# Redistribution of the adaLN weight-column loads over the MLP, query-projection, attention-pair and output-projection phases, with the matching wait counts

A Trainium2 kernel in raw Bass, reviewed for correctness before it was run.

## The reference

~~~python
import jax, jax.numpy as jnp
from jax import lax
import numpy as np
D_MODEL = 2048
BATCH = 1
SEQ = 256
DEPTH = 2
N_A = DEPTH // 2
N_B = DEPTH - N_A
CONV_WIDTH = 31
N_HEADS = 16
QK_NOPE_DIM = 128
QK_ROPE_DIM = 64
V_HEAD_DIM = 128
KV_LORA_RANK = 512
Q_LORA_RANK = 512
ROPE_THETA = 10000.0
Q_BLOCK = 128
D_FF = 4 * D_MODEL
EPS = 1e-6
NEG = -1e30
kernel_name = "yoco_conformer_mla_hybrid"
def rms_norm(x, g):
    xf = x.astype(jnp.float32)
    y = xf * lax.rsqrt(jnp.mean(xf * xf, axis=-1, keepdims=True) + EPS)
    return (y * g.astype(jnp.float32)).astype(x.dtype)
def layer_norm(x, g, b):
    xf = x.astype(jnp.float32)
    mu = jnp.mean(xf, axis=-1, keepdims=True)
    var = jnp.mean(jnp.square(xf - mu), axis=-1, keepdims=True)
    y = (xf - mu) * lax.rsqrt(var + EPS)
    return (y * g.astype(jnp.float32) + b.astype(jnp.float32)).astype(x.dtype)
def adaln(c, w, b, n):
    m = jax.nn.silu(c) @ w + b
    return jnp.split(m, n, axis=-1)
def modulate(h, shift, scale):
    return h * (1.0 + scale[:, None, :]) + shift[:, None, :]
def rope_tables(positions, dtype):
    inv = 1.0 / (ROPE_THETA ** (jnp.arange(0, QK_ROPE_DIM, 2, dtype=jnp.float32) / QK_ROPE_DIM))
    ang = positions.astype(jnp.float32)[..., None] * inv
    return jnp.cos(ang).astype(dtype), jnp.sin(ang).astype(dtype)
def apply_rope(x, cos, sin):
    x1, x2 = jnp.split(x, 2, axis=-1)
    return jnp.concatenate([x1 * cos - x2 * sin, x2 * cos + x1 * sin], axis=-1)
def conformer_conv(h, w_in, b_in, dw, dw_b, ln_g, ln_b, w_out, b_out):
    u = jax.nn.glu(h @ w_in + b_in, axis=-1)
    u = lax.conv_general_dilated(
        u, dw[:, None, :], window_strides=(1,), padding=[(CONV_WIDTH - 1, 0)],
        dimension_numbers=("NWC", "WIO", "NWC"), feature_group_count=D_MODEL) + dw_b
    u = jax.nn.silu(layer_norm(u, ln_g, ln_b))
    return u @ w_out + b_out
def mla_attention(q_nope, q_rope, k_nope, k_rope, v):
    b, s, h, _ = q_nope.shape
    nblk = s // Q_BLOCK
    scale = (QK_NOPE_DIM + QK_ROPE_DIM) ** -0.5
    qn = q_nope.reshape(b, nblk, Q_BLOCK, h, QK_NOPE_DIM).transpose(1, 0, 2, 3, 4)
    qr = q_rope.reshape(b, nblk, Q_BLOCK, h, QK_ROPE_DIM).transpose(1, 0, 2, 3, 4)
    key_pos = jnp.arange(s)
    def one_block(args):
        i, qn_b, qr_b = args
        sc = (jnp.einsum("bqhd,bkhd->bhqk", qn_b, k_nope)
              + jnp.einsum("bqhd,bkd->bhqk", qr_b, k_rope)).astype(jnp.float32) * scale
        q_pos = i * Q_BLOCK + jnp.arange(Q_BLOCK)
        mask = key_pos[None, :] <= q_pos[:, None]
        sc = jnp.where(mask[None, None], sc, NEG)
        p = jax.nn.softmax(sc, axis=-1).astype(v.dtype)
        return jnp.einsum("bhqk,bkhd->bqhd", p, v)
    out = lax.map(one_block, (jnp.arange(nblk), qn, qr))
    return out.transpose(1, 0, 2, 3, 4).reshape(b, s, h * V_HEAD_DIM)
def setup_inputs(seed: int = 0) -> dict:
    key = jax.random.key(seed)
    ks = iter(jax.random.split(key, 64))
    D = D_MODEL
    def nrm(shape, scale):
        return jax.random.normal(next(ks), shape, jnp.float32) * scale
    def gain(shape):
        return 1.0 + nrm(shape, 0.02)
    x = jax.random.normal(next(ks), (BATCH, SEQ, D), jnp.float32)
    c = jax.random.normal(next(ks), (BATCH, D), jnp.float32)
    positions = (jnp.arange(SEQ, dtype=jnp.int32)[None, :]
                 + jax.random.randint(next(ks), (BATCH, 1), 0, 1024, dtype=jnp.int32))
    ada_s = 0.1 * D ** -0.5
    return {
        "x": x, "c": c, "positions": positions,
        "w_ada_mix": nrm((DEPTH, D, 3 * D), ada_s), "b_ada_mix": nrm((DEPTH, 3 * D), 0.01),
        "w_ada_mlp": nrm((DEPTH, D, 3 * D), ada_s), "b_ada_mlp": nrm((DEPTH, 3 * D), 0.01),
        "g_pre_mix": gain((DEPTH, D)), "g_post_mix": gain((DEPTH, D)),
        "g_pre_mlp": gain((DEPTH, D)), "g_post_mlp": gain((DEPTH, D)),
        "conv_w_in": nrm((N_A, D, 2 * D), D ** -0.5), "conv_b_in": nrm((N_A, 2 * D), 0.01),
        "conv_dw": nrm((N_A, CONV_WIDTH, D), CONV_WIDTH ** -0.5), "conv_dw_b": nrm((N_A, D), 0.01),
        "conv_ln_g": gain((N_A, D)), "conv_ln_b": nrm((N_A, D), 0.01),
        "conv_w_out": nrm((N_A, D, D), D ** -0.5), "conv_b_out": nrm((N_A, D), 0.01),
        "w_ada_kv": nrm((D, 2 * D), ada_s), "b_ada_kv": nrm((2 * D,), 0.01), "g_kv": gain((D,)),
        "w_dkv": nrm((D, KV_LORA_RANK), D ** -0.5), "g_ckv": gain((KV_LORA_RANK,)),
        "w_kr": nrm((D, QK_ROPE_DIM), D ** -0.5),
        "w_uk": nrm((KV_LORA_RANK, N_HEADS * QK_NOPE_DIM), KV_LORA_RANK ** -0.5),
        "w_uv": nrm((KV_LORA_RANK, N_HEADS * V_HEAD_DIM), KV_LORA_RANK ** -0.5),
        "w_dq": nrm((N_B, D, Q_LORA_RANK), D ** -0.5), "g_cq": gain((N_B, Q_LORA_RANK)),
        "w_uq": nrm((N_B, Q_LORA_RANK, N_HEADS * (QK_NOPE_DIM + QK_ROPE_DIM)), Q_LORA_RANK ** -0.5),
        "w_o": nrm((N_B, N_HEADS * V_HEAD_DIM, D), (N_HEADS * V_HEAD_DIM) ** -0.5),
        "mlp_w_up": nrm((DEPTH, D, D_FF), D ** -0.5),
        "mlp_w_down": nrm((DEPTH, D_FF, D), D_FF ** -0.5),
    }
def reference(x, c, positions,
              w_ada_mix, b_ada_mix, w_ada_mlp, b_ada_mlp,
              g_pre_mix, g_post_mix, g_pre_mlp, g_post_mlp,
              conv_w_in, conv_b_in, conv_dw, conv_dw_b, conv_ln_g, conv_ln_b, conv_w_out, conv_b_out,
              w_ada_kv, b_ada_kv, g_kv,
              w_dkv, g_ckv, w_kr, w_uk, w_uv,
              w_dq, g_cq, w_uq, w_o,
              mlp_w_up, mlp_w_down):
    b, s, _ = x.shape
    cos, sin = rope_tables(positions, x.dtype)
    h = x
    k_nope = k_rope = v = None
    for l in range(DEPTH):
        shift, scale, gate = adaln(c, w_ada_mix[l], b_ada_mix[l], 3)
        hn = modulate(rms_norm(h, g_pre_mix[l]), shift, scale)
        if l < N_A:
            y = conformer_conv(hn, conv_w_in[l], conv_b_in[l], conv_dw[l], conv_dw_b[l],
                               conv_ln_g[l], conv_ln_b[l], conv_w_out[l], conv_b_out[l])
        else:
            j = l - N_A
            if j == 0:
                kv_shift, kv_scale = adaln(c, w_ada_kv, b_ada_kv, 2)
                kvn = modulate(rms_norm(h, g_kv), kv_shift, kv_scale)
                c_kv = rms_norm(kvn @ w_dkv, g_ckv)
                k_nope = (c_kv @ w_uk).reshape(b, s, N_HEADS, QK_NOPE_DIM)
                v = (c_kv @ w_uv).reshape(b, s, N_HEADS, V_HEAD_DIM)
                k_rope = apply_rope(kvn @ w_kr, cos, sin)
            c_q = rms_norm(hn @ w_dq[j], g_cq[j])
            q = (c_q @ w_uq[j]).reshape(b, s, N_HEADS, QK_NOPE_DIM + QK_ROPE_DIM)
            q_nope = q[..., :QK_NOPE_DIM]
            q_rope = apply_rope(q[..., QK_NOPE_DIM:], cos[:, :, None, :], sin[:, :, None, :])
            y = mla_attention(q_nope, q_rope, k_nope, k_rope, v) @ w_o[j]
        h = h + gate[:, None, :] * rms_norm(y, g_post_mix[l])
        shift, scale, gate = adaln(c, w_ada_mlp[l], b_ada_mlp[l], 3)
        hn = modulate(rms_norm(h, g_pre_mlp[l]), shift, scale)
        y = jnp.square(jax.nn.relu(hn @ mlp_w_up[l])) @ mlp_w_down[l]
        h = h + gate[:, None, :] * rms_norm(y, g_post_mlp[l])
    return h
_drawn_inputs = setup_inputs
def setup_inputs(seed=0):
    import zlib
    import numpy as np
    out = dict(_drawn_inputs(seed))
    spreads = {}
    factors = {'b_ada_mix': 3.95,
     'b_ada_mlp': 4.01,
     'g_pre_mix': 8.0,
     'g_post_mix': 8.0,
     'g_pre_mlp': 8.0,
     'g_post_mlp': 8.0,
     'conv_b_in': 8.0,
     'conv_dw_b': 8.0,
     'conv_ln_g': 8.0,
     'conv_ln_b': 8.0,
     'conv_b_out': 8.0,
     'b_ada_kv': 8.0,
     'g_kv': 8.0,
     'g_ckv': 8.0,
     'g_cq': 8.0}
    for name, (base, spread) in spreads.items():
        noise = np.random.default_rng([zlib.crc32(name.encode()), seed]).standard_normal(out[name].shape)
        drawn = base * np.exp(spread * noise) if base else spread * noise
        out[name] = __import__('jax').numpy.asarray(drawn.astype(out[name].dtype))
    for name, factor in factors.items():
        out[name] = (out[name] * factor).astype(out[name].dtype)
    return out
~~~

## The kernel before

This version passed the check below.

Parts that the change does not touch are left out, as marked.

~~~python
from collections import namedtuple
from contextlib import ExitStack
import concourse.bass as bass
import numpy as np
from concourse import mybir
P = 128
D = 2048
T = 256
NT = D // P
WIDTH = 31
HEADS, NOPE, ROPE, VDIM, RANK = 16, 128, 64, 128, 512
RT = RANK // P
FF = 4 * D
CHUNKS = FF // D
THETA = 10000.0
EPS = 1e-6
SCALE = float(NOPE + ROPE) ** -0.5
NEG = -1e30
PIECE = 2048
GT = 4
GP = NT // 4
G_OUT, G_MLP0 = 0, 4
G_DQ = G_MLP0 + 2 * GT * CHUNKS
G_KR, G_DKV, G_WO = G_DQ + 1, G_DQ + 2, G_DQ + 3
G_MLP1 = G_WO + 4
N_IN, N_OUT, N_MLP0 = 0, 32, 48
N_DQ = N_MLP0 + 8 * GP * CHUNKS
N_KR = N_DQ + GP
N_DKV = N_KR + 1
N_PAIR = N_DKV + GP
N_WO = N_PAIR + HEADS
N_MLP1 = N_WO + 4 * GP
N_ALL = N_MLP1 + 8 * GP * CHUNKS
M_MIX0, M_MLP0, M_KV, M_MIX1, M_MLP1 = 0, 48, 96, 128, 176
M_ALL = 224
IN_GROUPS = 2 * NT // GT
START_GROUPS = 4
PE_TAPS = 14
A_START, A_CONV, A_UP, A_DOWN = 32, 4, 2, 4
A_IN, A_OUT, A_M0 = 32, 64, 80
A_DKV = A_M0 + GT * CHUNKS * (A_UP + A_DOWN)
A_PAIR = A_DKV + 4
A_WO = A_PAIR + 16
A_WO_GROUP = 3
A_M1 = A_WO + 4 * A_WO_GROUP
C_BADA = 0
C_PREMIX, C_POSTMIX, C_PREMLP, C_POSTMLP = 224, 256, 288, 320
C_CONV = 352
CONV = GT + 2 * (WIDTH + 1)
C_LNG = C_CONV + IN_GROUPS * CONV
C_LNB, C_BOUT, C_GKV = C_LNG + 16, C_LNG + 32, C_LNG + 48
C_GCKV, C_GCQ = C_LNG + 64, C_LNG + 68
C_ALL = C_LNG + 72
K_INV, K_SIGN, K_IDENT, K_MASK = 0, 1, 2, 130
K_ALL = K_MASK + 3 * P
S_H0, S_MU, S_VAR, S_Y0, S_H1, S_Y1, S_H2, S_CQ, S_CKV, S_Y2, S_H3, S_Y3 = range(12)
SQUARES = [4, 0, 4, 4, 4, 4, 4, 1, 1, 4, 4, 4]
BATCHES = [4, 1, 4, 1, 4, 1, 4, 1, 1, 1, 4, 1]
PARTIALS = [0, 0, 0, 3, 0, 3, 0, 0, 0, 3, 0, 3]
Pos = namedtuple("Pos", "static loops")
def at_loop(n, *loops):
    return Pos(n, tuple(x for x in loops if x[1] is not None))
def fixed(n):
    return Pos(n, ())
def ahead(p, k):
    return Pos(p.static + k, p.loops)
def value(p, plus=0, times=1):
    n = times * (p.static + plus)
# ... lines 69 to 76 left out
def trunk(nc, x_t, c, pos, cols_d, consts_d, w_stream, ada_stream, out_t):
    f32, f32r, i32 = mybir.dt.float32, mybir.dt.float32r, mybir.dt.int32
    ALU, ACT, AX = mybir.AluOpType, mybir.ActivationFunctionType, mybir.AxisListType
    ctx = ExitStack()
    with ctx:
        def sb(name, shape, dt=f32):
            return ctx.enter_context(nc.sbuf_tensor(name, shape, dt))
        def sem(name):
            return ctx.enter_context(nc.semaphore(name))
        h = sb("h", [P, NT, T])
        with (nc.sbuf_tensor("diag0", [P, 2, PE_TAPS, P], f32) as diag0, nc.sbuf_tensor("xn_end", [P, NT * T * 2 - 2 * PE_TAPS * P], f32),
              nc.sbuf_tensor("xf", [P, NT, T], f32) as xf, nc.sbuf_tensor("diag1", [P, 2, PE_TAPS, P], f32) as diag1):
# ... lines 89 to 104 left out
        token_diag = sb("token_diag", [P, 2, P])
        mod = sb("mod", [P, M_ALL])
        mod_step = sb("mod_step", [P, 8])
        cols = sb("cols", [P, C_ALL])
# ... lines 109 to 122 left out
        ps = ctx.enter_context(nc.psum_tensor("ps", [P, 8, 512], f32))
# ... lines 124 to 136 left out
        ada_loaded = [sem(f"ada_loaded{s}") for s in range(2)]
        ada_used = sem("ada_used")
        mod_kept = sem("mod_kept")
        c_ready = sem("c_ready")
        hi_ready = sem("hi_ready")
# ... lines 142 to 193 left out
        wide_bank = {S_H0: 7, S_MU: 7, S_VAR: 7, S_CQ: 6, S_CKV: 6}
        for y_sum, h_sum, g_next in ((S_Y0, S_H1, G_MLP0), (S_Y1, S_H2, G_DQ), (S_Y2, S_H3, G_MLP1), (S_Y3, None, G_MLP1 + 8 * CHUNKS)):
            sum_bank[y_sum], wide_bank[y_sum] = banks_of(g_next), banks_of(g_next) + 1
            if h_sum is not None:
                sum_bank[h_sum], wide_bank[h_sum] = banks_of(g_next - 1), banks_of(g_next - 1) + 1
        LAST_OF = {G_MLP0: S_Y0, G_DQ: S_Y1, G_MLP1: S_Y2, G_MLP1 + 8 * CHUNKS: S_Y3}
# ... lines 200 to 203 left out
        def product_end(g):
            return GP * (START_GROUPS - 1) + g + 1 if g < START_GROUPS else GP * (g + 1)
        TAP_BANKS = (4, 5, 7, 4, 5, 7, 0, 2)
        def group_order(pieces, adas, lead=2):
            out = []
            for k in range(pieces):
# ... lines 210 to 212 left out
            return out
        def run_order(order, p, a, do_w, do_a):
            for kind, k in order:
                if kind == "w":
                    if p.loops or p.static + k < N_ALL:
                        do_w(ahead(p, k))
                else:
                    do_a(ahead(a, k))
        def looped(eng, count, body):
            body(None)
            with eng.Fori(1, count) as i:
                body(i)
        def mlp(eng, group, g0, n0, a0, ups, downs, u0):
            per = 4 * (ups + downs)
            def two(kind, c, i, u):
                off, a_off, adas = (0, 0, ups) if kind == "up" else (4, 4 * ups, downs)
                for j in range(2):
                    k = off + j
                    group(kind, at_loop(g0 + k, (8, c), (2, i)), at_loop(n0 + GP * k, (8 * GP, c), (2 * GP, i)),
                          at_loop(a0 + a_off + adas * j, (per, c), (2 * adas, i)), adas, at_loop(j, (2, i)), u, None)
            with eng.Fori(0, CHUNKS - 1) as c:
                with eng.Fori(0, 2) as i:
                    two("up", c, i, at_loop(u0, (4, c)))
                with eng.Fori(0, 2) as i:
                    two("down", c, i, at_loop(u0, (4, c)))
            k = CHUNKS - 1
            g0, n0, a0, u = g0 + 8 * k, n0 + 8 * GP * k, a0 + per * k, fixed(u0 + 4 * k)
            with eng.Fori(0, 2) as i:
                two("up", None, i, u)
            for k in range(4):
                group("down", fixed(g0 + 4 + k), fixed(n0 + GP * (4 + k)), fixed(a0 + 4 * ups + downs * k), downs, fixed(k), u, k)
        block = ctx.enter_context(nc.Block())
        @block.sync
        def _(sp):
            def load_w(p):
                s, n = p.static % 4, p.static
                if not p.loops and n < 4:
                    sp.wait_ge(ada_used, n + 3)
                elif n - 4 < N_OUT:
                    sp.wait_ge(native_used, value(p, -3))
                else:
                    sp.wait_ge(lo_ready, value(p, -3 - N_OUT, 2))
                sp.dma_start(raw[:, s, :], w_stream[value(p)]).then_inc(w_loaded[s], 16)
            def load_a(a):
                s = a.static % 2
                sp.wait_ge(ada_used, value(a, -1))
                sp.dma_start(ada[:, s, :], ada_stream[value(a)]).then_inc(ada_loaded[s], 16)
            def load_start(a):
                if 2 <= a < 6:
                    sp.dma_start(raw[:, a - 2, :], ada_stream[a]).then_inc(w_loaded[a - 2], 16)
                else:
                    if a >= 6:
                        sp.wait_ge(ada_used, a - 5 if a < 8 else a - 1)
                    sp.dma_start(ada[:, a % 2, :], ada_stream[a]).then_inc(ada_loaded[a % 2], 16)
            sp.dma_start(cb[:, :], c.rearrange("(o n) -> o n", o=1).broadcast_to([P, D])).then_inc(c_loaded, 16)
            sp.dma_start(cols[:, :], cols_d).then_inc(small_loaded, 16)
            sp.dma_start(consts[:, :], consts_d).then_inc(small_loaded, 16)
            sp.dma_start(posi[:, :], pos.rearrange("(o n) -> o n", o=1).broadcast_to([P, T])).then_inc(small_loaded, 16)
            for q in range(5):
                for k in range(8):
                    if q < 4:
                        load_start(8 * q + k)
                        if q == 0 and k % 2:
                            sp.dma_start(h[:, 2 * k - 2:2 * k + 2, :], x_t[:, 2 * k - 2:2 * k + 2, :]).then_inc(h_loaded[k // 2], 16)
                    if q and k % 2:
                        load_w(fixed(4 * (q - 1) + k // 2))
            def group(kind, g, n, a, per, t, u, q):
                run_order(group_order(GP, per), n, a, load_w, load_a)
            for k in range(IN_GROUPS):
                order = [x for x in group_order(GP, A_CONV, 0) if x[0] == "a" or k < IN_GROUPS - START_GROUPS]
                run_order(order, fixed(N_IN + GP * (START_GROUPS + k)), fixed(A_IN + A_CONV * k), load_w, load_a)
            load_w(fixed(N_OUT))
            load_w(fixed(N_OUT + 1))
            for k in range(4):
                group("out", None, fixed(N_OUT + GP * k), fixed(A_OUT + A_CONV * k), A_CONV, fixed(k), None, k)
            mlp(sp, group, G_MLP0, N_MLP0, A_M0, A_UP, A_DOWN, 0)
            run_order(group_order(GP, 0), fixed(N_DQ), None, load_w, load_a)
            run_order(group_order(1, 0), fixed(N_KR), None, load_w, load_a)
            run_order(group_order(GP, 4), fixed(N_DKV), fixed(A_DKV), load_w, load_a)
            def pairs(i, off):
                for k in range(2):
                    run_order(group_order(2, 2), at_loop(N_PAIR + 4 * off + 2 * k, (4, i)), at_loop(A_PAIR + 4 * off + 2 * k, (4, i)), load_w, load_a)
            looped(sp, 3, lambda i: pairs(i, 0))
            pairs(None, 3)
            for k in range(4):
                group("wo", None, fixed(N_WO + GP * k), fixed(A_WO + A_WO_GROUP * k), A_WO_GROUP, fixed(k), None, k)
            mlp(sp, group, G_MLP1, N_MLP1, A_M1, 1, 0, 16)
            for q in range(4):
                sp.wait_ge(h_ready, 12 + q + 1)
                sp.dma_start(out_t[:, 4 * q:4 * q + 4, :], h[:, 4 * q:4 * q + 4, :]).then_inc(stored, 16)
            sp.wait_ge(stored, 64)
        @block.scalar
        def _(act):
            def split_hi(p):
                s, d = p.static % 4, p.static % 2
                act.wait_ge(w_loaded[s], value(turn(p, 4), 2, 16))
                for half in range(2):
                    at = slice(half * PIECE // 2, (half + 1) * PIECE // 2)
                    wait(act, split_used, value(p, -N_OUT, 2) - 3 + half)
                    act.activation(wsp[:, d, 0, at], raw[:, s, at], ACT.Copy).then_inc(hi_ready, 1)
            def halves(g, n, b, tiles=4, pieces=GP):
                act.wait_ge(split_used, value(n, pieces - N_OUT, 2))
                wait(act, summed, value(g))
                act.activation(s1[:, 0:tiles, :], ps[:, b:b + tiles, T:2 * T], ACT.Copy).then_inc(low_copied, 1)
            def quarter(buf, q):
                return buf[:, 4 * q:4 * q + 4, :]
            def square_y(k, q, g):
# ... lines 320 to 322 left out
                act.wait_ge(squares, before(SQUARES, k) + q + 1)
                act.wait_ge(gates_ready, {S_Y0: 1, S_Y1: 2, S_Y2: 3, S_Y3: 4}[k])
                for t in range(4 * q, 4 * q + 4):
                    last = act.activation(y[:, t, :], y[:, t, :], ACT.Copy, scale=co_g[:, t:t + 1])
                last.then_inc(y_scaled, 1)
            def group(kind, g, n, a, per, t, u, q):
                run_order(group_order(GP, 0), n, a, split_hi, None)
                halves(g, n, 4 * (g.static % 2))
                if kind == "up":
# ... lines 332 to 360 left out
            def diagonals(g):
                wait(act, pe_taps, g - 1)
                for t in range(2):
                    for w in range(PE_TAPS):
                        c0 = C_CONV + CONV * g + GT + t * (WIDTH + 1) + w
                        made = act.activation(diag[g % 2][:, t, w, :], ident, ACT.Copy, scale=cols[:, c0:c0 + 1])
                made.then_inc(diag_ready, 1)
# ... lines 368 to 401 left out
            for k in range(4):
                group("out", fixed(G_OUT + k), fixed(N_OUT + GP * k), None, 0, None, None, k)
            def post_and_pre(ky, kh, r, outs):
                take_root(ky, D)
# ... lines 406 to 412 left out
            post_and_pre(S_Y0, S_H1, 0, [(xn, co_b, 0)])
            mlp(act, group, G_MLP0, N_MLP0, A_M0, A_UP, A_DOWN, 0)
            post_and_pre(S_Y1, S_H2, 1, [(hid, co_b2, 4)])
            split_hi(fixed(N_DQ + 2))
            split_hi(fixed(N_DQ + 3))
            shifted(xn, co_b, 8)
# ... lines 419 to 440 left out
            def evac_proj(p):
                b = p.static % 2
                act.wait_ge(split_used, value(p, 1, 4) + 2 * (N_PAIR - N_OUT))
                act.wait_ge(x_ready, 18)
                wait(act, scores, value(p))
                act.activation(kn, ps[:, 0, :].rearrange("p (j n) -> p j n", j=2), ACT.Copy)
                wait(act, o_done, value(p, -1))
                act.activation(vv[:, b], ps[:, 1, :].rearrange("p (j n) -> p j n", j=2), ACT.Copy).then_inc(kv_copied, 1)
            def pair(p, n, more):
                for k in range(2):
                    split_hi(ahead(n, 2 + k))
# ... lines 452 to 465 left out
            evac_proj(fixed(0))
            looped(act, 3, lambda i: [pair(at_loop(k, (2, i)), at_loop(N_PAIR + 2 * k, (4, i)), True) for k in range(2)])
            pair(fixed(6), fixed(N_PAIR + 12), True)
            pair(fixed(7), fixed(N_PAIR + 14), False)
            load_root_table()
            for k in range(4):
                group("wo", fixed(G_WO + k), fixed(N_WO + GP * k), None, 0, None, None, k)
            post_and_pre(S_Y2, S_H3, 2, [(xn, co_b, 14)])
            mlp(act, group, G_MLP1, N_MLP1, A_M1, 1, 0, 16)
            post_and_pre(S_Y3, None, 3, [])
        @block.vector
        def _(ve):
# ... lines 478 to 481 left out
            def settled():
                ve.wait_ge(step_done, steps[0])
            def split_lo(p):
                s, d = p.static % 4, p.static % 2
                for half in range(2):
# ... lines 487 to 489 left out
            def mod_column(a):
                if not a.loops:
                    return mod[:, a.static:a.static + 1]
                return mod_step[:, a.static % 8:a.static % 8 + 1]
            def keep_mod(a, per):
                if a.loops and per:
                    ve.wait_ge(ada_used, value(a, per))
                    for k in range(per):
                        c0 = (a.static + k) % 8
                        last = ve.tensor_copy(mod[:, bass.ds(value(a, k), 1)], mod_step[:, c0:c0 + 1])
                    last.then_inc(mod_kept, 1)
            def reduce_ada(a):
                s = a.static % 2
                ve.wait_ge(ada_loaded[s], value(turn(ahead(a, -4), 2), 1, 16))
                ve.tensor_tensor_reduce(out=ada[:, s, :], in0=ada[:, s, :], in1=cb[:, :], scale=1.0, scalar=0.0,
                                        op0=ALU.mult, op1=ALU.add, accum_out=mod_column(a)).then_inc(ada_used, 1)
            def add_halves(g, b):
                ve.wait_ge(low_copied, value(g, 1))
# ... lines 508 to 513 left out
            def group(kind, g, n, a, per, t, u, q):
                order = group_order(GP, per)
                if q == 0:
                    gate_gain(LAST_OF[g.static + 4])
                if q:
                    run_order(order[:2], n, a, split_lo, reduce_ada)
                    sum_quarter(LAST_OF[g.static - q + 4], q - 1)
                    order = order[2:]
                run_order(order, n, a, split_lo, reduce_ada)
                keep_mod(a, per)
                add_halves(g, 4 * (g.static % 2))
                at = bass.ds(value(t, 0, 4), 4)
# ... lines 526 to 539 left out
                ve.wait_ge(hid_ready, done + 1)
            def quarter(buf, q):
                return buf[:, 4 * q:4 * q + 4, :]
            def spread(k, mean=False):
                ve.wait_ge(col_ready, k + 1)
                wait(ve, wide_ready, k)
                if not mean:
                    step(ve.reciprocal(inv[:, :], col[:, :]))
                    settled()
                for u in range(2):
                    last = ve.tensor_scalar(token_diag[:, u, :], ident, (col if mean else inv)[:, u:u + 1], None, ALU.mult)
                last.then_inc(diag_set, 1)
                ve.wait_ge(wide_ready, k + 1)
            def wide(k, n=4):
                return ps[:, wide_bank[k]:wide_bank[k] + 1, 0:T].broadcast_to([P, n, T])
            def scale_shift(ca, cb_, m, gain):
                step(ve.tensor_tensor(cb_[:, :], mod[:, m:m + NT], cols[:, C_BADA + m:C_BADA + m + NT], ALU.add))
                step(ve.tensor_tensor(ca[:, :], mod[:, m + NT:m + 2 * NT], cols[:, C_BADA + m + NT:C_BADA + m + 2 * NT], ALU.add))
                settled()
                step(ve.scalar_tensor_tensor(ca[:, :], ca[:, :], 1.0, cols[:, gain:gain + NT], ALU.add, ALU.mult))
                settled()
            def gate_gain(k):
                m, gain, used, kept = {
                    S_Y0: (M_MIX0 + 32, C_POSTMIX, A_OUT, 0), S_Y1: (M_MLP0 + 32, C_POSTMLP, A_M0 + 16, 28),
                    S_Y2: (M_MIX1 + 32, C_POSTMIX + NT, A_DKV, 28), S_Y3: (M_MLP1 + 32, C_POSTMLP + NT, M_ALL, 48)}[k]
                ve.wait_ge(ada_used, used)
                wait(ve, mod_kept, kept)
                step(ve.tensor_tensor(co_g[:, :], mod[:, m:m + NT], cols[:, C_BADA + m:C_BADA + m + NT], ALU.add))
                settled()
                ve.tensor_tensor(co_g[:, :], co_g[:, :], cols[:, gain:gain + NT], ALU.mult).then_inc(gates_ready, 1)
            def times_gain(ca, r):
                wait(ve, h_ready, 4 * r)
                for t in range(NT):
                    last = ve.tensor_scalar(y[:, t, :], h[:, t, :], ca[:, t:t + 1], None, ALU.mult)
                step(last)
            def modulated(k, dst, cb_, i):
                settled()
                def times(q):
                    ve.tensor_tensor(quarter(y, q), quarter(y, q), wide(k), ALU.mult).then_inc(xf_ready, 1)
                times(0)
                for q in range(4):
                    if q < 3:
                        times(q + 1)
                    ve.wait_ge(xhi, i + q + 1)
                    for t in range(4 * q, 4 * q + 4):
                        last = ve.scalar_tensor_tensor(dst[:, t, 1, :], y[:, t, :], cb_[:, t:t + 1], dst[:, t, 0, :].bitcast(f32),
                                                       ALU.add, ALU.subtract)
                    last.then_inc(x_ready, 1)
            def residual(k, r):
# ... lines 589 to 624 left out
            for q in range(4):
                for a in range(8 * q, 8 * q + 8):
# ... lines 627 to 633 left out
                    ve.tensor_tensor_reduce(out=buf, in0=buf, in1=cb[:, :], scale=1.0, scalar=0.0,
                                            op0=ALU.mult, op1=ALU.add, accum_out=mod[:, m:m + 1]).then_inc(ada_used, 1)
                if q == 0:
                    spread(S_H0)
                    for k in range(4):
                        ve.tensor_tensor(quarter(y, k), quarter(h, k), wide(S_H0), ALU.mult).then_inc(start_normed, 1)
                ve.wait_ge(ada_used, 8 * q + 8)
                at = slice(4 * q, 4 * q + 4)
                shift, scale = slice(M_MIX0 + 4 * q, M_MIX0 + 4 * q + 4), slice(M_MIX0 + NT + 4 * q, M_MIX0 + NT + 4 * q + 4)
# ... lines 643 to 649 left out
            OWN = 2 * (WIDTH - PE_TAPS)
# ... lines 651 to 664 left out
            def add_taps(g):
                for k in range(A_CONV // 2):
                    reduce_ada(fixed(A_IN + A_CONV * g + k))
                if g >= 4:
                    finish_conv(g - 4)
                    ve.wait_ge(conv_done, g - 3)
                ve.wait_ge(u_ready, g + 1)
                for w in range(PE_TAPS, WIDTH):
                    if w == (PE_TAPS + WIDTH) // 2:
                        for k in range(A_CONV // 2, A_CONV):
                            reduce_ada(fixed(A_IN + A_CONV * g + k))
                    for t in range(2):
                        acc, u = accumulator(g)[:, t, :], ubuf[:, g % 4, t, w:w + T]
                        c0 = C_CONV + CONV * g + GT + t * (WIDTH + 1)
                        if w == PE_TAPS:
                            ve.tensor_scalar(acc, u, cols[:, c0 + w:c0 + w + 1], cols[:, c0 + WIDTH:c0 + WIDTH + 1],
# ... lines 681 to 684 left out
            for kind, g in ("g0", "g1", "g2", "g3", "t0", "g4", "t1", "t2", "t3", "g5", "t4", "g6", "t5", "g7", "t6", "t7"):
                (gated if kind == "g" else add_taps)(int(g))
            split_lo(fixed(N_OUT))
            for g in range(IN_GROUPS - 4, IN_GROUPS):
                finish_conv(g)
            split_lo(fixed(N_OUT + 1))
            ve.wait_ge(conv_done, IN_GROUPS)
            spread(S_MU, mean=True)
            for q in range(4):
                ve.tensor_tensor(quarter(y, q), quarter(y, q), wide(S_MU), ALU.subtract).then_inc(centred, 1)
            spread(S_VAR)
            for q in range(4):
                ve.tensor_tensor(quarter(y, q), quarter(y, q), wide(S_VAR), ALU.mult).then_inc(scaled, 1)
            for q in range(4):
                ve.wait_ge(xhi, q + 1)
                ve.tensor_tensor(hid[:, 4 * q:4 * q + 4, 1, :], quarter(y, q), hid[:, 4 * q:4 * q + 4, 0, :].bitcast(f32),
                                 ALU.subtract).then_inc(x_ready, 1)
            for k in range(4):
                group("out", fixed(G_OUT + k), fixed(N_OUT + GP * k), fixed(A_OUT + A_CONV * k), A_CONV, fixed(k), None, k)
            def clear_y():
                step(ve.memset(y[:, :, :], 0.0))
                settled()
            ve.wait_ge(evac_done, G_MLP0)
            ve.wait_ge(ada_used, A_M0)
            scale_shift(co_a, co_b, M_MLP0, C_PREMLP)
            residual(S_Y0, 0)
            times_gain(co_a, 1)
            spread(S_H1)
            modulated(S_H1, xn, co_b, 4)
            ve.wait_ge(x_ready, 8)
            clear_y()
            mlp(ve, group, G_MLP0, N_MLP0, A_M0, A_UP, A_DOWN, 0)
            ve.wait_ge(evac_done, G_DQ)
            ve.wait_ge(ada_used, A_DKV)
            scale_shift(co_a2, co_b2, M_MIX1, C_PREMIX + NT)
            scale_shift(co_a, co_b, M_KV, C_GKV)
            residual(S_Y1, 1)
            times_gain(co_a2, 2)
            spread(S_H2)
            modulated(S_H2, hid, co_b2, 8)
            split_lo(fixed(N_DQ + 2))
            ve.wait_ge(x_ready, 12)
            times_gain(co_a, 2)
            split_lo(fixed(N_DQ + 3))
            modulated(S_H2, xn, co_b, 12)
            split_lo(fixed(N_DQ + 4))
            split_lo(fixed(N_DQ + 5))
            def rank_sum(g, i):
                add_halves(fixed(g), banks_of(g))
                ve.wait_ge(x_ready, 16)
                ve.tensor_copy(quarter(y, 2 * i), s0[:, :, :]).then_inc(evac_done, 1)
            def rank_norm(k, i, gain, dst):
                spread(k)
                step(ve.tensor_tensor(quarter(y, 2 * i), quarter(y, 2 * i), wide(k), ALU.mult))
                settled()
                for t in range(RT):
                    last = ve.tensor_scalar(y[:, 8 * i + t, :], y[:, 8 * i + t, :], cols[:, gain + t:gain + t + 1], None, ALU.mult)
                last.then_inc(xf_ready, 1)
                ve.wait_ge(xhi, 16 + i + 1)
                ve.tensor_tensor(dst[:, :, 1, :], quarter(y, 2 * i), dst[:, :, 0, :].bitcast(f32), ALU.subtract).then_inc(x_ready, 1)
            rank_sum(G_DQ, 0)
            split_lo(fixed(N_KR + 2))
            b = banks_of(G_KR)
            ve.wait_ge(low_copied, G_KR + 1)
            ve.wait_ge(evac_done, G_KR)
            ve.tensor_tensor(s0[:, 0, :], ps[:, b, 0:T], s1[:, 0, :], ALU.add).then_inc(summed, 1)
            ve.wait_ge(summed, G_KR + 1)
            step(ve.tensor_tensor(s2[0:ROPE, 0, :], s0[0:ROPE, 0, :], table[0:ROPE, :], ALU.mult))
            step(ve.tensor_tensor(s2[0:ROPE, 1, :], s0[ROPE:P, 0, :], table[ROPE:P, :], ALU.mult))
            settled()
            ve.tensor_tensor(krope[:, :], s2[0:ROPE, 0, :], s2[0:ROPE, 1, :], ALU.add).then_inc(evac_done, 1)
            split_lo(fixed(N_DKV + 2))
            rank_norm(S_CQ, 0, C_GCQ, cq)
            reduce_ada(fixed(A_DKV))
            reduce_ada(fixed(A_DKV + 1))
            split_lo(fixed(N_DKV + 3))
            reduce_ada(fixed(A_DKV + 2))
            reduce_ada(fixed(A_DKV + 3))
            split_lo(fixed(N_DKV + 4))
            split_lo(fixed(N_DKV + 5))
            rank_sum(G_DKV, 1)
            rank_norm(S_CKV, 1, C_GCKV, ckv)
            def evac_proj(p):
                ve.wait_ge(split_used, value(p, 1, 4) + 2 * (N_PAIR - N_OUT))
                wait(ve, scores, value(p))
                ve.tensor_copy(qn, ps[:, 2, :].rearrange("p (j n) -> p j n", j=2))
                tab = table[:, :].rearrange("p (o n) -> p o n", o=1).broadcast_to([P, 2, T])
                both = ps[:, 3, :].rearrange("p (j n) -> p j n", j=2)
                wait(ve, q_ready, value(p))
                ve.tensor_tensor(s2[0:ROPE, 0:2, :], both[0:ROPE], tab[0:ROPE], ALU.mult).then_inc(q_step, 1)
                ve.tensor_tensor(s2[0:ROPE, 2:4, :], both[ROPE:P], tab[ROPE:P], ALU.mult).then_inc(q_step, 1)
                ve.wait_ge(q_step, value(p, 1, 2))
                ve.tensor_tensor(qr, s2[0:ROPE, 0:2, :], s2[0:ROPE, 2:4, :], ALU.add).then_inc(q_ready, 1)
            def pair(p, n, a, more):
                run_order(group_order(2, 2), n, a, split_lo, reduce_ada)
                keep_mod(a, 2)
                ve.wait_ge(scores, value(p, 1))
                wait(ve, turned, value(p))
                ve.tensor_tensor(pr, ps[:, 4:6, 0:3 * P], mask.broadcast_to([P, 2, 3 * P]), ALU.add).then_inc(masked, 1)
                ve.wait_ge(masked, value(p, 1))
                ve.tensor_reduce(stat[:, 0, :, 0], pr[:, :, 0:P], AX.X, ALU.max)
                ve.tensor_reduce(stat[:, 0, :, 1], pr[:, :, P:3 * P], AX.X, ALU.max).then_inc(maxed, 1)
                ve.wait_ge(maxed, value(p, 0, 2) + 1)
                ve.tensor_scalar(stat[:, 0, :, :], stat[:, 0, :, :], -SCALE, None, ALU.mult).then_inc(maxed, 1)
                ve.wait_ge(exps, value(p, 1))
                ve.reciprocal(stat[:, 2, :, :], stat[:, 1, :, :]).then_inc(prob_step, 1)
                ve.wait_ge(prob_step, value(p, 0, 2) + 1)
                for j in range(2):
                    for t in range(2):
                        lo, hi = (0, P) if t == 0 else (P, 3 * P)
                        last = ve.tensor_scalar(pr[:, j, lo:hi], pr[:, j, lo:hi], stat[:, 2, j, t:t + 1], None, ALU.mult)
                last.then_inc(prob_step, 1)
                if more:
                    evac_proj(ahead(p, 1))
                ve.wait_ge(o_hi, value(p, 1))
                at = bass.ds(value(p, 0, 2), 2)
                ve.tensor_tensor(hid[:, at, 1, :], ps[:, 4, :].rearrange("p (j n) -> p j n", j=2), hid[:, at, 0, :].bitcast(f32),
                                 ALU.subtract).then_inc(o_ready, 1)
            evac_proj(fixed(0))
            looped(ve, 3, lambda i: [pair(at_loop(k, (2, i)), at_loop(N_PAIR + 2 * k, (4, i)), at_loop(A_PAIR + 2 * k, (4, i)), True)
                                     for k in range(2)])
            pair(fixed(6), fixed(N_PAIR + 12), fixed(A_PAIR + 12), True)
            pair(fixed(7), fixed(N_PAIR + 14), fixed(A_PAIR + 14), False)
            for k in range(4):
                group("wo", fixed(G_WO + k), fixed(N_WO + GP * k), fixed(A_WO + A_WO_GROUP * k), A_WO_GROUP, fixed(k), None, k)
            ve.wait_ge(evac_done, G_MLP1)
            ve.wait_ge(ada_used, A_M1)
            ve.wait_ge(mod_kept, 32)
            scale_shift(co_a, co_b, M_MLP1, C_PREMLP + NT)
            residual(S_Y2, 2)
            times_gain(co_a, 3)
            spread(S_H3)
            modulated(S_H3, xn, co_b, 18)
            ve.wait_ge(x_ready, 22)
            clear_y()
            mlp(ve, group, G_MLP1, N_MLP1, A_M1, 1, 0, 16)
            ve.wait_ge(evac_done, G_MLP1 + 8 * CHUNKS)
            residual(S_Y3, 3)
        @block.tensor
        def _(pe):
            def product(g, n, src, ready, at, between=None):
                b = 4 * (g.static % 2)
                wait(pe, summed, value(g, -1))
                for j in range(GP):
                    if between and j in between:
                        between[j]()
                    if ready is not None:
                        pe.wait_ge(ready, at + j + 1)
                    d = (n.static + j) % 2
                    for k in range(4):
                        if k % 2 == 0:
                            pe.wait_ge(lo_ready, value(n, j - N_OUT, 2) + k // 2 + 1)
                        for o in range(GT):
                            at_w = slice((k * GT + o) * P, (k * GT + o + 1) * P)
                            kt = 4 * j + k
                            first, end = kt == 0, kt == NT - 1
                            def high():
                                return pe.matmul(ps[:, b + o, :], wsp[:, d, 0, at_w], src[:, kt, :, :].rearrange("p a n -> p (a n)"), start=first, stop=end)
                            def low():
                                return pe.matmul(ps[:, b + o, 0:T], wsp[:, d, 1, at_w], src[:, kt, 0, :], start=False, stop=False)
                            if first:
                                high()
# ... lines 847 to 852 left out
            def over_partitions(k, src, first, end):
                for u in range(2):
                    last = pe.matmul(ps[:, sum_bank[k], u:u + 1], src[:, P * u:P * u + P], ones[:, 0:1],
                                     start=first and u == 0, stop=end and u == 1, skip_group_check=True)
                return last
            def spread(k):
                pe.wait_ge(diag_set, k + 1)
                for u in range(2):
                    last = pe.matmul(ps[:, wide_bank[k], P * u:P * u + P], ones[:, :], token_diag[:, u, :], start=True, stop=True)
                last.then_inc(wide_ready, 1)
            def sum_y(k, g):
                pe.wait_ge(summed, g)
                pe.wait_ge(partial, before(PARTIALS, k + 1))
                for q in range(3):
                    over_partitions(k, s2[:, q, :], q == 0, False)
                pe.wait_ge(squares, before(SQUARES, k + 1))
                for t in range(4):
                    last = over_partitions(k, s3[:, t, :], False, t == 3)
                last.then_inc(total, 1)
                spread(k)
# ... lines 873 to 886 left out
            def unsplit(g, n, j):
                s = n % 4
                pe.wait_ge(w_loaded[s], 16 * (n // 4 + 2))
                for k in range(4):
                    for o in range(GT):
                        kt, at_w = 4 * j + k, slice((k * GT + o) * P, (k * GT + o + 1) * P)
                        last = pe.matmul(ps[:, in_bank(g) + o // 2, T * (o % 2):T * (o % 2) + T], raw[:, s, at_w], xf[:, kt, :],
                                         start=kt == 0 and o % 2 == 0, stop=kt == NT - 1 and o % 2 == 1, skip_group_check=True)
                last.then_inc(native_used, 1)
            for j in range(GP):
                pe.wait_ge(xin_ready, j + 1)
                for g in range(START_GROUPS):
# ... lines 899 to 901 left out
            def in_product(g):
                pe.wait_ge(u_ready, {4: 1, 5: 2, 6: 5, 7: 6}[g])
                for j in range(GP):
                    unsplit(g, GP * g + j, j)
            def add_taps(g):
                pe.wait_ge(diag_ready, g + 1)
# ... lines 908 to 926 left out
            for k in range(4):
                product(fixed(G_OUT + k), fixed(N_OUT + GP * k), hid, x_ready, 0)
            sum_y(S_Y0, G_MLP0 - 1)
            sum_quarters(S_H1)
            mlp(pe, group, G_MLP0, N_MLP0, A_M0, A_UP, A_DOWN, 0)
            sum_y(S_Y1, G_DQ - 1)
            sum_quarters(S_H2)
# ... lines 934 to 1016 left out
            project_kv(fixed(0), fixed(N_PAIR))
            def pair(p, n, more):
                score(p)
                if more:
# ... lines 1021 to 1025 left out
            pair(fixed(7), None, False)
            pe.wait_ge(o_ready, HEADS // 2)
            for k in range(4):
                product(fixed(G_WO + k), fixed(N_WO + GP * k), hid, None, 0)
# ... lines 1030 to 1084 left out
def _constants():
    k = np.zeros((P, K_ALL), np.float32)
    inv = 1.0 / (np.float32(THETA) ** (np.arange(0, ROPE, 2, dtype=np.float32) / np.float32(ROPE)))
    k[:, K_INV] = np.tile(inv.astype(np.float32), 4)
# ... lines 1089 to 1094 left out
def kernel(**inputs):
# ... lines 1096 to 1109 left out
    args = [nc.dram_tensor(n, v.shape, mybir.dt.from_np(v.dtype), kind="ExternalInput").ap() for n, v in arrays.items()]
    out = nc.dram_tensor("out_t", (P, NT, T), mybir.dt.float32, kind="ExternalOutput").ap()
# ... lines 1112 to 1116 left out
~~~

## The change

The change evens out the stream of 224 adaLN weight blocks against the main weight stream. The first MLP's down groups carry three blocks instead of four, the query-down projection takes four, each attention pair takes three instead of two, and each `wo` group takes four instead of three. The mix gate of the second layer is now finished during attention, so its consumer waits for `A_WO` instead of `A_DKV`. The waits on `ada_used` and `mod_kept` are moved to suit.

~~~diff
--- before.py
+++ after.py
@@ -35,14 +35,15 @@
 M_ALL = 224
 IN_GROUPS = 2 * NT // GT
 START_GROUPS = 4
 PE_TAPS = 14
-A_START, A_CONV, A_UP, A_DOWN = 32, 4, 2, 4
+A_START, A_CONV, A_UP, A_DOWN = 32, 4, 2, 3
 A_IN, A_OUT, A_M0 = 32, 64, 80
-A_DKV = A_M0 + GT * CHUNKS * (A_UP + A_DOWN)
+A_DQ = A_M0 + GT * CHUNKS * (A_UP + A_DOWN)
+A_DKV = A_DQ + 4
 A_PAIR = A_DKV + 4
-A_WO = A_PAIR + 16
-A_WO_GROUP = 3
+A_PER_PAIR, A_WO_GROUP = 3, 4
+A_WO = A_PAIR + A_PER_PAIR * HEADS // 2
 A_M1 = A_WO + 4 * A_WO_GROUP
 C_BADA = 0
 C_PREMIX, C_POSTMIX, C_PREMLP, C_POSTMLP = 224, 256, 288, 320
 C_CONV = 352
@@ -285,14 +286,15 @@
             load_w(fixed(N_OUT + 1))
             for k in range(4):
                 group("out", None, fixed(N_OUT + GP * k), fixed(A_OUT + A_CONV * k), A_CONV, fixed(k), None, k)
             mlp(sp, group, G_MLP0, N_MLP0, A_M0, A_UP, A_DOWN, 0)
-            run_order(group_order(GP, 0), fixed(N_DQ), None, load_w, load_a)
+            run_order(group_order(GP, 4), fixed(N_DQ), fixed(A_DQ), load_w, load_a)
             run_order(group_order(1, 0), fixed(N_KR), None, load_w, load_a)
             run_order(group_order(GP, 4), fixed(N_DKV), fixed(A_DKV), load_w, load_a)
             def pairs(i, off):
                 for k in range(2):
-                    run_order(group_order(2, 2), at_loop(N_PAIR + 4 * off + 2 * k, (4, i)), at_loop(A_PAIR + 4 * off + 2 * k, (4, i)), load_w, load_a)
+                    run_order(group_order(2, A_PER_PAIR), at_loop(N_PAIR + 4 * off + 2 * k, (4, i)),
+                              at_loop(A_PAIR + A_PER_PAIR * (2 * off + k), (2 * A_PER_PAIR, i)), load_w, load_a)
             looped(sp, 3, lambda i: pairs(i, 0))
             pairs(None, 3)
             for k in range(4):
                 group("wo", None, fixed(N_WO + GP * k), fixed(A_WO + A_WO_GROUP * k), A_WO_GROUP, fixed(k), None, k)
@@ -560,9 +562,9 @@
                 settled()
             def gate_gain(k):
                 m, gain, used, kept = {
                     S_Y0: (M_MIX0 + 32, C_POSTMIX, A_OUT, 0), S_Y1: (M_MLP0 + 32, C_POSTMLP, A_M0 + 16, 28),
-                    S_Y2: (M_MIX1 + 32, C_POSTMIX + NT, A_DKV, 28), S_Y3: (M_MLP1 + 32, C_POSTMLP + NT, M_ALL, 48)}[k]
+                    S_Y2: (M_MIX1 + 32, C_POSTMIX + NT, A_WO, 34), S_Y3: (M_MLP1 + 32, C_POSTMLP + NT, M_ALL, 34 + 14)}[k]
                 ve.wait_ge(ada_used, used)
                 wait(ve, mod_kept, kept)
                 step(ve.tensor_tensor(co_g[:, :], mod[:, m:m + NT], cols[:, C_BADA + m:C_BADA + m + NT], ALU.add))
                 settled()
@@ -714,19 +716,23 @@
             ve.wait_ge(x_ready, 8)
             clear_y()
             mlp(ve, group, G_MLP0, N_MLP0, A_M0, A_UP, A_DOWN, 0)
             ve.wait_ge(evac_done, G_DQ)
-            ve.wait_ge(ada_used, A_DKV)
+            ve.wait_ge(ada_used, A_DQ)
             scale_shift(co_a2, co_b2, M_MIX1, C_PREMIX + NT)
             scale_shift(co_a, co_b, M_KV, C_GKV)
             residual(S_Y1, 1)
             times_gain(co_a2, 2)
             spread(S_H2)
             modulated(S_H2, hid, co_b2, 8)
             split_lo(fixed(N_DQ + 2))
+            reduce_ada(fixed(A_DQ))
+            reduce_ada(fixed(A_DQ + 1))
             ve.wait_ge(x_ready, 12)
             times_gain(co_a, 2)
             split_lo(fixed(N_DQ + 3))
+            reduce_ada(fixed(A_DQ + 2))
+            reduce_ada(fixed(A_DQ + 3))
             modulated(S_H2, xn, co_b, 12)
             split_lo(fixed(N_DQ + 4))
             split_lo(fixed(N_DQ + 5))
             def rank_sum(g, i):
@@ -775,10 +781,10 @@
                 ve.tensor_tensor(s2[0:ROPE, 2:4, :], both[ROPE:P], tab[ROPE:P], ALU.mult).then_inc(q_step, 1)
                 ve.wait_ge(q_step, value(p, 1, 2))
                 ve.tensor_tensor(qr, s2[0:ROPE, 0:2, :], s2[0:ROPE, 2:4, :], ALU.add).then_inc(q_ready, 1)
             def pair(p, n, a, more):
-                run_order(group_order(2, 2), n, a, split_lo, reduce_ada)
-                keep_mod(a, 2)
+                run_order(group_order(2, A_PER_PAIR), n, a, split_lo, reduce_ada)
+                keep_mod(a, A_PER_PAIR)
                 ve.wait_ge(scores, value(p, 1))
                 wait(ve, turned, value(p))
                 ve.tensor_tensor(pr, ps[:, 4:6, 0:3 * P], mask.broadcast_to([P, 2, 3 * P]), ALU.add).then_inc(masked, 1)
                 ve.wait_ge(masked, value(p, 1))
@@ -800,17 +806,17 @@
                 at = bass.ds(value(p, 0, 2), 2)
                 ve.tensor_tensor(hid[:, at, 1, :], ps[:, 4, :].rearrange("p (j n) -> p j n", j=2), hid[:, at, 0, :].bitcast(f32),
                                  ALU.subtract).then_inc(o_ready, 1)
             evac_proj(fixed(0))
-            looped(ve, 3, lambda i: [pair(at_loop(k, (2, i)), at_loop(N_PAIR + 2 * k, (4, i)), at_loop(A_PAIR + 2 * k, (4, i)), True)
+            looped(ve, 3, lambda i: [pair(at_loop(k, (2, i)), at_loop(N_PAIR + 2 * k, (4, i)), at_loop(A_PAIR + A_PER_PAIR * k, (2 * A_PER_PAIR, i)), True)
                                      for k in range(2)])
-            pair(fixed(6), fixed(N_PAIR + 12), fixed(A_PAIR + 12), True)
-            pair(fixed(7), fixed(N_PAIR + 14), fixed(A_PAIR + 14), False)
+            pair(fixed(6), fixed(N_PAIR + 12), fixed(A_PAIR + 6 * A_PER_PAIR), True)
+            pair(fixed(7), fixed(N_PAIR + 14), fixed(A_PAIR + 7 * A_PER_PAIR), False)
             for k in range(4):
                 group("wo", fixed(G_WO + k), fixed(N_WO + GP * k), fixed(A_WO + A_WO_GROUP * k), A_WO_GROUP, fixed(k), None, k)
             ve.wait_ge(evac_done, G_MLP1)
             ve.wait_ge(ada_used, A_M1)
-            ve.wait_ge(mod_kept, 32)
+            ve.wait_ge(mod_kept, 34)
             scale_shift(co_a, co_b, M_MLP1, C_PREMLP + NT)
             residual(S_Y2, 2)
             times_gain(co_a, 3)
             spread(S_H3)
~~~

## The check

The check is the build for the chip, then a run in the instruction-level simulator with its race detector on. The run must end, and the outputs must be finite and agree with the reference within bounds. The ways it can end:

A. it passes
B. a data race: two accesses to the same memory (SBUF, PSUM or DRAM) that nothing orders, a PSUM bank conflict among them
C. a semaphore race: a wait that different increments can meet, or an increment or clear that is not ordered with a wait and can change what the wait sees
D. deadlock or hang: instructions wait on each other for ever, whether the build finds the cycle, the simulator stops, or the run times out
E. NaN or inf turns up in an output or on the way
F. wrong values: finite, but they differ from the reference by more than the check allows
G. a read of memory that was never written or still holds another tile's data, or an access out of bounds
H. the build refuses the kernel: no space, an operand or instruction that the hardware rules do not allow, or a check of the builder such as low-precision accumulation
I. the chip stops the program with an error

## The review, before the run

**Totals.** `A_DQ` = 80 + 16·5 = 160, `A_DKV` = 164, `A_PAIR` = 168, `A_WO` = 168 + 24 = 192, and `A_M1` = 192 + 16 = 208. The last MLP adds 16, which gives 224 = `M_ALL`. Every block is still loaded and reduced once, in the same order on the sync and vector queues.

**Ada slots.** The slot is `a.static % 2`, so loop strides must be even. They are 20 for `c`, 4 and 6 for `i` in the first MLP, 4 for `c` and 2 for `i` in the last, and 6 for pairs. `turn(..., 2)` divides all of them exactly. The second pair starts at 171, odd in both streams. `load_a` waits `ada_used >= a-1`, which protects the slot. Safe.

**`mod_step` columns.** The down groups use 88..90 and 91..93, columns 0..2 and 3..5. Pairs use 168..170 and 171..173, the same columns. `keep_mod` uses the same `% 8` and waits `ada_used` before it copies. Reuse stays on the vector queue, as before, behind its own wait for `summed` after a group's copies or for `masked` after a pair's. Safe.

**DQ phase.** Sync now interleaves four `load_a` calls with `N_DQ+2..5`. Vector reduces `A_DQ`, `A_DQ+1` after `split_lo(N_DQ+2)` and the other two after `split_lo(N_DQ+3)`. `load_a(A_DQ+2)` needs only the reduction of `A_DQ`. `load_w(N_DQ+4)` and `load_w(N_DQ+5)` need low splits of pieces `N_DQ` and `N_DQ+1`, finished earlier under the two-piece lead. No cycle.

**Modulation reads before attention.** `scale_shift` for `M_MIX1` reads columns 128..159 and for `M_KV` 96..127. `ada_used >= 160` and the earlier `mod_kept >= 28` cover both. Safe.

**Second mix gate.** It reads columns 160..175. DQ and DKV write 160..167 directly, pairs 0 and 1 write 168..173 directly, and pair 2 supplies 174 and 175 through `mod_step`. Waiting for `A_WO` = 192 is satisfiable: 168 + 8·3 = 192 reductions precede `wo`. For the `mod_kept` wait, 29 would be enough.

**`mod_kept` counts: least trust.** `keep_mod` increments once per call, through `last.then_inc(mod_kept, 1)`, and only `if a.loops and per`. The number of blocks per call does not matter.

- First MLP: three trips of the `c` loop, each with 4 up and 4 down groups, give 24. The last chunk's up loop gives 4. Its down groups use `fixed(...)` and give none. Total 28.
- Pairs: `looped(ve, 3, ...)` first runs `body(None)`. There `at_loop` drops the `None` loop, so pairs 0 and 1 give no increment. `eng.Fori(1, count)` runs i = 1, 2 with two pairs each and gives 4. Pairs 6 and 7 are fixed. Total 32.
- Last MLP: 3·4 + 4 up groups give 16; down groups have `per` = 0. Total 48.

The old code had exactly 28, 32 and 48. Changing `keep_mod(a, 2)` to `keep_mod(a, A_PER_PAIR)` adds copies but no increments.

The new waits ask for 34, in `S_Y2: (M_MIX1 + 32, C_POSTMIX + NT, A_WO, 34)` and `ve.wait_ge(mod_kept, 34)`. That is 28 + 6, as if all three passes of `looped` kept columns. The expression `34 + 14` still comes to the right 48, which hides the error in the split.

`gate_gain(S_Y2)` runs at `q == 0` of the first `wo` group, before that group's splits and reductions. The vector queue stands at 32 and waits for 34. The only code shown that increments `mod_kept` is `keep_mod`, on that same queue, and its next call that increments lies in the last MLP behind this wait. Vector stops for ever. The tensor engine then lacks `lo_ready` for the `wo` pieces, sync stalls behind it, and the final stores never happen.

**Other suspicions.** `group_order(2, 3)` is a new shape in partly hidden code, but `group_order(GP, 3)` and other uneven shapes were used before. No tile, PSUM bank, dtype or matmul changes. The largest dynamic `mod` column in the looped chunks of the first MLP is 139, in bounds.

Chances: A 4, B 2, C 1, D 90, E 0, F 1, G 1, H 1, I 0.

Forecast: D.

## The result

The version deadlocked.

~~~text
DeadlockException: Deadlock detected!
simulate(): machine quiescent with 52 timeline(s) still parked — deadlock:
  core 0 I-1060: parked on SemWait { wait: SyncWait { sync_type: semaphore, id: 112, ant_name: Some("ada_used"), wait_mode: sem_ge_imm, wait_value: Some(193), wait_reg: None }, receive_overhead_ns: 0 }
  core 0 I-11402: parked on DeviceAcquire { device: Engine { engine: PE, component: WAIT_STAGE }, role: OTHER, parts: DeviceParts { mask: 65535, mode: 0 } }
  core 0 I-11402: parked on SemWait { wait: SyncWait { sync_type: semaphore, id: 116, ant_name: Some("lo_ready"), wait_mode: sem_ge_imm, wait_value: Some(343), wait_reg: None }, receive_overhead_ns: 29 }
  core 0 I-11403: parked on DeviceAcquire { device: Engine { engine: PE, component: WAIT_STAGE }, role: OTHER, parts: DeviceParts { mask: 65535, mode: 0 } }
  core 0 I-11404: parked on DeviceAcquire { device: Engine { engine: PE, component: WAIT_STAGE }, role: OTHER, parts: DeviceParts { mask: 65535, mode: 0 } }
  core 0 I-11405: parked on DeviceAcquire { device: Engine { engine: PE, component: WAIT_STAGE }, role: OTHER, parts: DeviceParts { mask: 65535, mode: 0 } }
  core 0 I-11406: parked on DeviceAcquire { device: Engine { engine: PE, component: WAIT_STAGE }, role: OTHER, parts: DeviceParts { mask: 65535, mode: 0 } }
  core 0 I-11407: parked on DeviceAcquire { device: Engine { engine: PE, component: WAIT_STAGE }, role: OTHER, parts: DeviceParts { mask: 65535, mode: 0 } }
  core 0 I-11408: parked on DeviceAcquire { device: Engine { engine: PE, component: WAIT_STAGE }, role: OTHER, parts: DeviceParts { mask: 65535, mode: 0 } }
  core 0 I-11409: parked on DeviceAcquire { device: Engine { engine: PE, component: WAIT_STAGE }, role: OTHER, parts: DeviceParts { mask: 65535, mode: 0 } }
  core 0 I-11417: parked on DeviceAcquire { device: Engine { engine: PE, component: WAIT_STAGE }, role: OTHER, parts: DevicePa
~~~

## The repair

A later version passed the same check. Against the failing version:

~~~diff
--- before.py
+++ after.py
@@ -557,19 +557,19 @@
             def scale_shift(ca, cb_, m, gain):
                 step(ve.tensor_tensor(cb_[:, :], mod[:, m:m + NT], cols[:, C_BADA + m:C_BADA + m + NT], ALU.add))
                 step(ve.tensor_tensor(ca[:, :], mod[:, m + NT:m + 2 * NT], cols[:, C_BADA + m + NT:C_BADA + m + 2 * NT], ALU.add))
                 settled()
                 step(ve.scalar_tensor_tensor(ca[:, :], ca[:, :], 1.0, cols[:, gain:gain + NT], ALU.add, ALU.mult))
                 settled()
             def gate_gain(k):
                 m, gain, used, kept = {
                     S_Y0: (M_MIX0 + 32, C_POSTMIX, A_OUT, 0), S_Y1: (M_MLP0 + 32, C_POSTMLP, A_M0 + 16, 28),
-                    S_Y2: (M_MIX1 + 32, C_POSTMIX + NT, A_WO, 34), S_Y3: (M_MLP1 + 32, C_POSTMLP + NT, M_ALL, 34 + 14)}[k]
+                    S_Y2: (M_MIX1 + 32, C_POSTMIX + NT, A_WO, 32), S_Y3: (M_MLP1 + 32, C_POSTMLP + NT, M_ALL, 48)}[k]
                 ve.wait_ge(ada_used, used)
                 wait(ve, mod_kept, kept)
                 step(ve.tensor_tensor(co_g[:, :], mod[:, m:m + NT], cols[:, C_BADA + m:C_BADA + m + NT], ALU.add))
                 settled()
                 ve.tensor_tensor(co_g[:, :], co_g[:, :], cols[:, gain:gain + NT], ALU.mult).then_inc(gates_ready, 1)
             def times_gain(ca, r):
                 wait(ve, h_ready, 4 * r)
                 for t in range(NT):
                     last = ve.tensor_scalar(y[:, t, :], h[:, t, :], ca[:, t:t + 1], None, ALU.mult)
@@ -809,19 +809,19 @@
             evac_proj(fixed(0))
             looped(ve, 3, lambda i: [pair(at_loop(k, (2, i)), at_loop(N_PAIR + 2 * k, (4, i)), at_loop(A_PAIR + A_PER_PAIR * k, (2 * A_PER_PAIR, i)), True)
                                      for k in range(2)])
             pair(fixed(6), fixed(N_PAIR + 12), fixed(A_PAIR + 6 * A_PER_PAIR), True)
             pair(fixed(7), fixed(N_PAIR + 14), fixed(A_PAIR + 7 * A_PER_PAIR), False)
             for k in range(4):
                 group("wo", fixed(G_WO + k), fixed(N_WO + GP * k), fixed(A_WO + A_WO_GROUP * k), A_WO_GROUP, fixed(k), None, k)
             ve.wait_ge(evac_done, G_MLP1)
             ve.wait_ge(ada_used, A_M1)
-            ve.wait_ge(mod_kept, 34)
+            ve.wait_ge(mod_kept, 32)
             scale_shift(co_a, co_b, M_MLP1, C_PREMLP + NT)
             residual(S_Y2, 2)
             times_gain(co_a, 3)
             spread(S_H3)
             modulated(S_H3, xn, co_b, 18)
             ve.wait_ge(x_ready, 22)
             clear_y()
             mlp(ve, group, G_MLP1, N_MLP1, A_M1, 1, 0, 16)
             ve.wait_ge(evac_done, G_MLP1 + 8 * CHUNKS)
~~~

## Which parts matter

Each of these was run through the same check:

- only the part of the repair at lines 566 to 566 (from `S_Y2: (M_MIX1 + 32, C_POSTMIX + NT, A_WO, 34), S_Y3: (M_MLP1 + 32, C_P`) of the failing version: deadlocked, as before
- only the part of the repair at lines 818 to 818 (from `ve.wait_ge(mod_kept, 34)`) of the failing version: deadlocked, as before

## Why

The fault is two wait values on `mod_kept`. They are `S_Y2: (M_MIX1 + 32, C_POSTMIX + NT, A_WO, 34)` in `gate_gain`, and `ve.wait_ge(mod_kept, 34)` ahead of the last MLP. The increments ahead of each in the vector queue bring the semaphore to 32.

The only increment shown is in `keep_mod`. It fires once per call, and only under `if a.loops and per`:

- First MLP: three trips of `c`, eight groups each, give 24. The peeled chunk's up loop gives 4, and its down groups are `fixed(...)`. The sum is 28.
- Pairs: `looped` first runs `body(None)`, and `at_loop` drops a loop whose index is `None`, so pairs 0 and 1 add nothing. `eng.Fori(1, count)` with count 3 makes two trips of two pairs, which add 4. Pairs 6 and 7 are fixed. The sum is 32.

The value 34 equals 28 plus three passes of two. A third block per pair adds a copy inside the call, not an increment.

In the vector queue the order is: the pairs, then `gate_gain(S_Y2)` at `q == 0` of the first `wo` group, then that group's splits and reductions, then the second wait, then the last MLP. The next increments of `mod_kept` lie in the last MLP, behind both waits. The vector engine therefore waits for work later in its own queue.

The printed values fit this exactly.

- `A_WO` is 192, so 192 reductions are done and `gate_gain`'s wait on `ada_used` is met. `load_a` of block 194 waits for `ada_used` of 193, which is the reduction of block 192, behind `gate_gain`. That is the parked `ada_used` wait of 193.
- `N_WO` is 201. The `wo` product waits for 2·(201 + j − 32) + 1 at its k = 0. At j = 2 this is 343, the first low half of piece 203.
- Pieces 201 and 202 had been split during pair 7, two pieces ahead, which brings `lo_ready` to 342. Piece 203 is split in the first `wo` group, also behind `gate_gain`.
- Apart from one entry with the number of the parked PE wait itself, I-11402, the printed PE instructions parked on `WAIT_STAGE` carry later numbers and are consistent with instructions queued behind it.

The repair sets both waits to 32. Each part alone deadlocked as before. With only line 566 changed, the wait at 818 still asks for 34 ahead of the last MLP. With only line 818 changed, `gate_gain` still stops. Both are needed. Writing `48` for `34 + 14` changes no value.

This is a cure and does not merely silence the check. The looped pairs keep columns 174 to 185, complete at count 32. The gate reads 160 to 175 and `scale_shift` for `M_MLP1` reads 176 to 207. The remaining columns are written directly and are covered by the `ada_used` waits. The redistribution of blocks itself stays unchanged in the version that passed.

The message is cut off before any line that names `mod_kept`, so the vector engine's own park is inferred from these values and from the two partial runs. The partial runs' messages are not printed, so their stopping points are read from the code. `group_order` is partly left out; the two-piece lead is taken from the calls and from the value 343.

## On a chip

It would hang on a chip too (not run): the code puts a wait for 34 ahead of every remaining increment of `mod_kept` on the same queue. The Trainium skill's page "Debugging Trainium Hangs" lists unsatisfiable semaphore waits among the causes of kernel hangs, and such a stall outlives the execute timeout.

## The review in hindsight

The review forecast D and named both waits. What decided it was counting calls to `keep_mod` rather than blocks or passes. It noticed that `looped` runs `body(None)`, that `at_loop` then drops the loop, and that `if a.loops and per` skips those two pairs, so the count is 32 and not 34. It also saw that the sum `34 + 14` is still right, and it placed the next increment behind the waiting instruction in the same queue.

The account of what stalls afterwards is loose. It says "sync stalls behind it" just after naming the tensor engine. The tool shows a park on `ada_used` of 193, a semaphore that the vector engine's reductions raise, so `load_a` is held by the vector engine directly. It also says the tensor engine lacks `lo_ready` "for the `wo` pieces". The parked value 343 shows that the first two of those pieces had been split and the third had not. Working out `value(n, j - N_OUT, 2)` for `N_WO`, together with the two-piece lead of the splits, would have given that. Neither point affects the forecast.

## What to carry to other kernels

When a change alters how much work a loop body does, recount each semaphore by the increments issued: once per call or per item, with peeled passes and guards such as `if a.loops` taken into account. Compare that count with every wait on the semaphore at its place in the queue. A wait that asks for more than the earlier code can supply hangs if the remaining increments come later in the same queue. Check every wait on the counter, since correcting only one of the two here still deadlocked.
